# A change to a kernel

A Trainium2 kernel in Tile. Each change is traced through the code before it is run; then its result is given, and at the end why.

## The inputs

From the reference program:

~~~python
D_MODEL = 1024
BATCH = 1
SEQ = 512
DEPTH = 2
HG_HEADS = 4
HG_DK = 128
HG_DV = 128
HG_CHUNK = 64
HG_QK = HG_HEADS * HG_DK
HG_W = HG_HEADS * HG_DV
SG_GROUPS = 4
SG_CHUNK = 128
SG_W = 512
SG_GW = SG_W // SG_GROUPS
AT_QHEADS = 8
AT_KVHEADS = 2
AT_HD = 64
AT_WINDOW = 128
AT_BLOCK = 128
AT_W = AT_QHEADS * AT_HD
AT_KVW = AT_KVHEADS * AT_HD
ROPE_THETA = 10000.0
N_BRANCH = 3
EPS = 1e-6
N_IN = 3 * HG_QK + 2 * HG_W + 3 * SG_W + 2 * AT_W + 2 * AT_KVW + N_BRANCH * D_MODEL
kernel_name = 'hybrid_hgrn2_gmlp_swa_gated_block'
_drawn_inputs = setup_inputs
def setup_inputs(seed: int = 0) -> dict:
    key = jax.random.key(seed)
    ks = jax.random.split(key, 16)
    f32 = jnp.float32
    nrm = lambda k, shape, scale: jax.random.normal(k, shape, f32) * scale
    return {
        'x': jax.random.normal(ks[0], (BATCH, SEQ, D_MODEL), f32),
        'w_in': nrm(ks[1], (DEPTH, D_MODEL, N_IN), D_MODEL ** -0.5),
        'norm_gain': 1.0 + nrm(ks[2], (DEPTH, D_MODEL), 0.02),
        'lb_logits': nrm(ks[3], (DEPTH, 2 * HG_QK), 1.0),
        'hg_norm_gain': 1.0 + nrm(ks[4], (DEPTH, HG_HEADS, HG_DV), 0.02),
        'sg_ln_gain': 1.0 + nrm(ks[5], (DEPTH, SG_W), 0.02),
        'sg_ln_bias': nrm(ks[6], (DEPTH, SG_W), 0.02),
        'w_spatial': nrm(ks[7], (DEPTH, SG_GROUPS, SG_CHUNK, SG_CHUNK), SG_CHUNK ** -0.5),
        'b_spatial': 1.0 + nrm(ks[8], (DEPTH, SG_GROUPS, SG_CHUNK), 0.02),
        'q_norm_gain': 1.0 + nrm(ks[9], (DEPTH, AT_HD), 0.02),
        'k_norm_gain': 1.0 + nrm(ks[10], (DEPTH, AT_HD), 0.02),
        'sink_logits': nrm(ks[11], (DEPTH, AT_QHEADS), 0.5),
        'w_branch_a': nrm(ks[12], (DEPTH, HG_W, D_MODEL), HG_W ** -0.5),
        'w_branch_b': nrm(ks[13], (DEPTH, SG_W, D_MODEL), SG_W ** -0.5),
        'w_branch_c': nrm(ks[14], (DEPTH, AT_W, D_MODEL), AT_W ** -0.5),
        'w_out': nrm(ks[15], (DEPTH, D_MODEL, D_MODEL), D_MODEL ** -0.5),
    }
def setup_inputs(seed=0):
    import zlib
    import numpy as np
    out = dict(_drawn_inputs(seed))
    spreads = {}
    factors = {'hg_norm_gain': 6.476,
     'sg_ln_gain': 8.0,
     'sg_ln_bias': 8.0,
     'b_spatial': 8.0,
     'q_norm_gain': 8.0,
     'k_norm_gain': 8.0,
     'sink_logits': 8.0}
    for name, (base, spread) in spreads.items():
        noise = np.random.default_rng([zlib.crc32(name.encode()), seed]).standard_normal(out[name].shape)
        drawn = base * np.exp(spread * noise) if base else spread * noise
        out[name] = __import__('jax').numpy.asarray(drawn.astype(out[name].dtype))
    for name, factor in factors.items():
        out[name] = (out[name] * factor).astype(out[name].dtype)
    return out
~~~

## The kernel

This version passes the check below.

~~~python
import numpy as np
import concourse.bass as bass
from concourse import mybir
from concourse.masks import make_identity
F32 = mybir.dt.float32
F32R = mybir.dt.float32r
I32 = mybir.dt.int32
AF = mybir.ActivationFunctionType
ALU = mybir.AluOpType
AX = mybir.AxisListType.X
PSUM = bass.MemoryType.PSUM
P = 128
D = 1024
T = 512
L = 2
NT = T // P
KT = D // P
H = 4
EPS = 1e-6
NEG = -3.0e38
GC1 = 0.044715
GC2 = 2.0 * 0.7978845608028654
C_QA, C_FF, C_FB, C_IA, C_ZA = 0, 512, 1024, 1536, 2048
C_UB, C_VB, C_ZB = 2560, 3072, 3584
C_QC, C_KV, C_ZC = 4096, 4608, 4864
C_GA, C_GB, C_GC = 5376, 6400, 7424
R_LNG, R_LNB, R_BS, R_GQ, R_GQS, R_GK, R_GKS, R_SINK, R_LEN = 0, 512, 1024, 1536, 1600, 1664, 1728, 1792, 1800
V_LB, V_HG, V_LEN = 0, 16, 24
def weight_plan():
    plan = []
    def nat(c):
        plan.append(("n", c, 0))
        plan.append(("n", c, 1))
    for c in (C_QC, C_QC + 256):
        nat(c)
    for g in range(2):
        plan.append(("z", g))
    nat(C_KV)
    for g in range(2, 4):
        plan.append(("z", g))
    for c in (C_IA, C_IA + 256):
        nat(c)
    for h in range(H):
        for c in (C_QA, C_FF, C_FB, C_ZA):
            plan.append(("t", c + P * h))
    for br, cg in ((2, C_GC), (0, C_GA), (1, C_GB)):
        if br == 0:
            nat(C_VB)
            nat(C_VB + 256)
            for g in range(4):
                plan.append(("t", C_UB + P * g))
                plan.append(("t", C_ZB + P * g))
        for j in range(KT):
            plan.append(("t", cg + P * j))
            if j % 2 == 0:
                plan.append(("b", br, j))
    for u in range(4):
        plan.append(("o", u, 0))
        plan.append(("o", u, 1))
    return plan
PLAN = weight_plan()
NW = len(PLAN)
def pack_weights(w_in, wa, wb, wc, wo):
    out = np.empty((L * NW, P, 1024), w_in.dtype)
    for l in range(L):
        wi = w_in[l].reshape(KT, P, -1)
        wcp = wc[l].reshape(2, 4, 64, D).transpose(1, 0, 2, 3)
        br = [w.reshape(4, P, D) for w in (wa[l], wb[l], wcp)]
        w2 = wo[l].reshape(KT, P, D)
        for i, it in enumerate(PLAN):
            if it[0] == "t":
                blk = wi[:, :, it[1] : it[1] + P]
            elif it[0] == "z":
                g = C_ZC + it[1] * 64
                blk = np.concatenate([wi[:, :, g : g + 64], wi[:, :, g + 256 : g + 320]], axis=2)
            elif it[0] == "n":
                blk = wi[4 * it[2] : 4 * it[2] + 4, :, it[1] : it[1] + 256]
            elif it[0] == "b":
                w = br[it[1]]
                j = it[2]
                blk = np.concatenate([w[:, :, j * P : (j + 1) * P], w[:, :, (j + 1) * P : (j + 2) * P]], axis=0)
            else:
                blk = w2[4 * it[2] : 4 * it[2] + 4, :, it[1] * 256 : it[1] * 256 + 256]
            out[l * NW + i] = blk.transpose(1, 0, 2).reshape(P, 1024)
    return out
def custom(tile, off, dims):
    a = tile[:]
    return bass.AP(a.tensor, a.offset + off, [list(a.ap[0])] + [list(d) for d in dims])
def hybrid_kernel(tc, x, wpk, brow, gainb, pvec, wsp, trig, amask, imask, out):
    nc = tc.nc
    from contextlib import ExitStack
    with ExitStack() as es:
        cp = es.enter_context(tc.tile_pool(name="const", bufs=1))
        wp = es.enter_context(tc.tile_pool(name="wts", bufs=4))
        sb = es.enter_context(tc.tile_pool(name="work", bufs=2))
        pp = es.enter_context(tc.tile_pool(name="psum", bufs=3, space=PSUM))
        dp = es.enter_context(tc.tile_pool(name="spill", bufs=1, space=bass.MemoryType.DRAM))
        build(nc, tc, cp, wp, sb, pp, dp, x, wpk, brow, gainb, pvec, wsp, trig, amask, imask, out)
N_RAW, N_HI, N_LO = 4, 4, 4
N_M4, N_T2, N_PM, N_PS = 19, 8, 3, 5
def build(nc, tc, cp, wp, sb, pp, dp, x, wpk, brow, gainb, pvec, wsp, trig, amask, imask, out):
    V, S, G, E = nc.vector, nc.scalar, nc.gpsimd, nc.tensor
    cnt = [0]
    def nm(s):
        cnt[0] += 1
        return f"{s}_{cnt[0]}"
    def m4(shape=(P, 1024), dt=F32):
        return sb.tile(list(shape), dt, name=nm("m4"), tag="m4", bufs=N_M4)
    def t2(shape=(P, 512), dt=F32):
        return sb.tile(list(shape), dt, name=nm("t2"), tag="t2", bufs=N_T2)
    def small(n):
        return sb.tile([P, n], F32, name=nm("sm"), tag="small", bufs=24)
    def ps_main(shape=(P, 512)):
        return pp.tile(list(shape), F32, name=nm("pm"), tag="pm", bufs=N_PM)
    def ps_side(shape=(P, 512), dt=F32):
        return pp.tile(list(shape), dt, name=nm("ps"), tag="ps", bufs=N_PS)
    wstate = {"loaded": 0, "conv": 0}
    raws, his, los = {}, {}, {}
    def w_load_to(i):
        while wstate["loaded"] < min(i, L * NW):
            k = wstate["loaded"]
            t = wp.tile([P, 1024], F32, name=nm("wr"), tag="wr", bufs=N_RAW)
            pin(nc.sync.dma_start(t, wpk[k]))
            raws[k] = t
            wstate["loaded"] += 1
    def w_conv_to(i, order=None):
        while wstate["conv"] < min(i, L * NW):
            k = wstate["conv"]
            w_load_to(k + 1)
            r = raws.pop(k)
            hi = wp.tile([P, 1024], F32R, name=nm("wh"), tag="wh", bufs=N_HI)
            lo = wp.tile([P, 1024], F32R, name=nm("wl"), tag="wl", bufs=N_LO)
            split(r, hi, lo, order)
            his[k], los[k] = hi, lo
            wstate["conv"] += 1
    def split(src, hi_dst, lo_dst, order=None):
        a = S.copy(hi_dst, src)
        b = V.tensor_tensor(lo_dst, src, hi_dst.bitcast(F32), ALU.subtract)
        if order is not None:
            order(a)
            order(b)
    pin = tc.keep_in_program_order
    wi = [0]
    def w_next():
        i = wi[0]
        wi[0] += 1
        w_conv_to(i + 1)
        return his[i], los[i]
    def w_ahead(n):
        w_conv_to(wi[0] + n)
        w_load_to(wi[0] + n + N_RAW)
    def x_tile(src, tb):
        t = m4()
        pin(nc.sync.dma_start(t, src[tb * P : (tb + 1) * P, :]))
        return t
    def load_gain(l):
        t = m4()
        pin(nc.sync.dma_start(t, gainb[l].partition_broadcast(P)))
        return t
    xt = [x_tile(x, 0)]
    w_load_to(1)
    gain = load_gain(0)
    w_load_to(2)
    xt += [x_tile(x, tb) for tb in range(1, NT)]
    x1 = dp.tile([T, D], F32, name="x1")
    touch = small(1)
    V.memset(touch, 0.0)
    S.activation(touch, touch, AF.Sigmoid)
    ident = cp.tile([P, P], F32, name="ident")
    make_identity(nc, ident)
    identr = cp.tile([P, P], F32R, name="identr")
    V.tensor_copy(identr, ident)
    warm = ps_side()
    for _ in range(32):
        E.matmul(warm[:, :P], ident, ident, start=True, stop=True)
    def rstd(ss, n, scale, eng):
        v, y, a = small(n), small(n), small(n)
        eng.tensor_scalar(v, ss, scale, EPS, ALU.mult, ALU.add)
        eng.tensor_scalar(y.bitcast(I32), v.bitcast(I32), -0.5, float(0x5F3759DF), ALU.mult, ALU.add)
        eng.tensor_scalar_mul(v, v, -0.5)
        for _ in range(3):
            eng.tensor_tensor(a, y, y, ALU.mult)
            eng.tensor_tensor(a, a, v, ALU.mult)
            eng.scalar_tensor_tensor(y, a, 1.5, y, ALU.add, ALU.mult)
        return y
    def rope_row(l):
        rr = cp.tile([P, R_LEN - R_GQ], F32, name=nm("rr"), tag="rr", bufs=1)
        pin(nc.sync.dma_start(rr, brow[l, R_GQ:].partition_broadcast(P)))
        return rr
    def rope_tables(rr):
        tabs = cp.tile([P, 4, NT, 64], F32, name=nm("tabs"), tag="tabs", bufs=1)
        for i, sc in enumerate((0.125, 0.125, 1.0, 1.0)):
            gb = rr[:, 64 * i : 64 * i + 64].unsqueeze(1).broadcast_to((P, NT, 64))
            pin(V.scalar_tensor_tensor(tabs[:, i], trg[:, i % 2], sc, gb, ALU.mult, ALU.mult))
        return tabs
    def gate_consts(l, eng):
        br = cp.tile([P, R_GQ], F32, name=nm("br"), tag="br", bufs=1)
        eng.dma_start(br, brow[l, :R_GQ].partition_broadcast(P))
        ws = cp.tile([P, 4, P], F32, name=nm("ws"), tag="ws", bufs=1)
        eng.dma_start(ws, wsp[l])
        return br, ws
    class Prelude:
        def __init__(self, gain):
            self.gain = gain
            self.xs = {}
            self.r = {}
            self.hth = sb.tile([P, KT, T], F32R, name=nm("hth"), tag="hth", bufs=1)
            self.htl = sb.tile([P, KT, T], F32R, name=nm("htl"), tag="htl", bufs=1)
        def stats(self, tbs, eng, order=None):
            n = len(tbs)
            ss = small(n)
            for i, tb in enumerate(tbs):
                self.xs[tb] = m4()
                a = S.activation(self.xs[tb], xt[tb], AF.Square, accum_out=ss[:, i : i + 1])
                if order is not None:
                    order(a)
            r = rstd(ss, n, 1.0 / D, eng)
            for i, tb in enumerate(tbs):
                self.r[tb] = r[:, i : i + 1]
        def scale(self, tbs):
            for tb in tbs:
                V.scalar_tensor_tensor(self.xs[tb], xt[tb], self.r[tb], self.gain, ALU.mult, ALU.mult)
        def turn(self, tb, order=None):
            for half in range(2):
                pt = ps_side((P, 4, P))
                for k in range(4):
                    kk = half * 4 + k
                    E.transpose(pt[:, k, :], self.xs[tb][:, kk * P : (kk + 1) * P], ident)
                ks, ts = slice(4 * half, 4 * half + 4), slice(tb * P, (tb + 1) * P)
                split(pt, self.hth[:, ks, ts], self.htl[:, ks, ts], order)
    pre = Prelude(gain)
    pre.stats([0], V, pin)
    w_conv_to(1, pin)
    pre.scale([0])
    w_conv_to(2, pin)
    pre.stats([1], V, pin)
    pre.turn(0, pin)
    pre.scale([1])
    w_conv_to(3, pin)
    pre.turn(1, pin)
    w_conv_to(4, pin)
    pre.stats([2, 3], V, pin)
    trg = cp.tile([P, 2, NT, 64], F32, name="trg")
    pin(nc.sync.dma_start(trg, trig))
    rr = rope_row(0)
    w_load_to(N_RAW)
    am = cp.tile([P, 3 * P], F32, name="am")
    nc.sync.dma_start(am, amask)
    im = cp.tile([P, 5, 32], I32, name="im")
    nc.sync.dma_start(im, imask)
    pvc = cp.tile([P, V_LEN], F32, name="pvc")
    nc.sync.dma_start(pvc, pvec)
    lb = cp.tile([P, L, 8], F32, name="lb")
    oml = cp.tile([P, L, 8], F32, name="oml")
    def lower_bounds():
        lg = pvc[:, V_LB : V_LB + 16].rearrange("p (l c) -> p l c", l=L)
        mx = small(8)
        V.tensor_tensor(mx, lg[:, 0, :], lg[:, 1, :], ALU.max)
        ex = cp.tile([P, L, 8], F32, name="ex")
        for l in range(L):
            V.tensor_tensor(ex[:, l, :], lg[:, l, :], mx, ALU.subtract)
        S.activation(ex, ex, AF.Exp)
        den = small(8)
        V.tensor_tensor(den, ex[:, 0, :], ex[:, 1, :], ALU.add)
        rden = small(8)
        V.reciprocal(rden, den)
        for l in range(L):
            V.tensor_tensor(ex[:, l, :], ex[:, l, :], rden, ALU.mult)
        V.tensor_tensor(lb[:, 0, :], ex[:, 0, :], ex[:, 0, :], ALU.subtract)
        cs = small(8)
        V.tensor_tensor(cs, ex[:, 0, :], ex[:, 1, :], ALU.add)
        V.tensor_tensor(lb[:, 1, :], cs, ex[:, 0, :], ALU.subtract)
        V.tensor_scalar_max(lb, lb, 0.0)
        V.tensor_scalar(oml, lb, -1.0, 1.0, ALU.mult, ALU.add)
    def nat_pair(units, hth, htl, pair, mid=None):
        po = ps_main((P, 2, 256))
        for k in range(2):
            if k == 1 and mid is not None:
                mid()
            tb = 2 * pair + k
            n = 0
            for kt in range(8):
                wh, wl = units[kt // 4]
                o = (kt % 4) * 256
                lh = hth(kt, tb)
                ll = htl(kt, tb)
                for a, b in ((lh, wh), (ll, wh), (lh, wl)):
                    E.matmul(po[:, k, :], a, b[:, o : o + 256], start=n == 0, stop=n == 23)
                    n += 1
        return po
    def t_block(wh, wl, o, mvh, mvl, nk, mid=None):
        po = ps_main()
        n = 0
        for kt in range(nk):
            if kt == nk // 2 and mid is not None:
                mid()
            a = wh[:, o + kt * P : o + (kt + 1) * P]
            b = wl[:, o + kt * P : o + (kt + 1) * P]
            for s, m in ((a, mvh(kt)), (a, mvl(kt)), (b, mvh(kt))):
                E.matmul(po, s, m, start=n == 0, stop=n == 3 * nk - 1)
                n += 1
        return po
    sides = []
    credit = [0.0]
    turn = [0]
    WIDTH = 2
    def step(waiting):
        act = [g for g in sides[:WIDTH] if g not in waiting]
        if not act:
            return None
        turn[0] += 1
        g = act[turn[0] % len(act)]
        try:
            c = next(g)
        except StopIteration:
            sides.remove(g)
            return 0.0
        if c is None:
            waiting.append(g)
            return 0.0
        return c
    def advance(us):
        credit[0] += us
        waiting = []
        while sides and credit[0] > 0:
            c = step(waiting)
            if c is None:
                break
            credit[0] -= c
        credit[0] = min(credit[0], 2.0 * us if sides else 0.0)
    def flush(upto=()):
        while sides and (not upto or any(u in sides for u in upto)):
            step([])
        credit[0] = min(credit[0], 0.0)
    for l in range(L):
        hth, htl = pre.hth, pre.htl
        hg = pvc[:, V_HG + 4 * l : V_HG + 4 * l + 4]
        def hnat(t):
            return lambda kt, tb: t[:, kt, tb * P : (tb + 1) * P]
        def htok(t):
            return lambda kt: t[:, kt, :]
        hN = (hnat(hth), hnat(htl))
        hT = (htok(hth), htok(htl))
        def yget(ts):
            return lambda kt: ts[kt // 2][:, kt % 2, :]
        def ytiles():
            return [m4((P, 2, T), F32R) for _ in range(2)], [m4((P, 2, T), F32R) for _ in range(2)]
        def between(us, extra):
            if extra is not None:
                extra()
            advance(us)
        def nat_units(handlers, us, mids=()):
            n = len(handlers)
            u = []
            for pair in range(2):
                for i in range(n):
                    if pair == 0:
                        u.append((w_next(), w_next()))
                    extra = mids[i] if pair == 0 and i < len(mids) else None
                    po = nat_pair(u[i], *hN, pair, lambda: between(us, extra))
                    if pair == 1:
                        w_ahead(i + 1)
                    handlers[i](pair, po)
                    advance(us)
        def main_t():
            po = t_block(*w_next(), 0, *hT, KT, lambda: advance(2.6))
            w_ahead(1)
            return po
        qt = [None] * NT
        ktt = []
        vC = t2((P, NT, P))
        def norm_rope(src, nh, it, pair):
            w = 2 * nh * 64
            s4 = src.rearrange("p b (h d) -> p b h d", d=64)
            sq, a, b = t2(), t2(), t2()
            S.activation(sq[:, :w].rearrange("p (b n) -> p b n", b=2), src, AF.Square)
            a4 = a[:, :w].rearrange("p (b h d) -> p b h d", b=2, d=64)
            b4 = b[:, :w].rearrange("p (b h d) -> p b h d", b=2, d=64)
            tC = tabs[0][:, it, 2 * pair : 2 * pair + 2, :].unsqueeze(2).broadcast_to((P, 2, nh, 64))
            tS = tabs[0][:, it + 1, 2 * pair : 2 * pair + 2, :].unsqueeze(2).broadcast_to((P, 2, nh, 64))
            V.tensor_tensor(a4, s4, tC, ALU.mult)
            V.tensor_tensor(b4[:, :, :, 0:32], s4[:, :, :, 32:64], tS[:, :, :, 0:32], ALU.mult)
            V.tensor_tensor(b4[:, :, :, 32:64], s4[:, :, :, 0:32], tS[:, :, :, 32:64], ALU.mult)
            ss = small(2 * nh)
            V.tensor_reduce(ss, sq[:, :w].rearrange("p (h d) -> p h d", d=64), AX, ALU.add)
            V.tensor_tensor(a[:, :w], a[:, :w], b[:, :w], ALU.add)
            r = rstd(ss, 2 * nh, 1.0 / 64, V)
            return a[:, :w].rearrange("p (h d) -> p h d", d=64), r.unsqueeze(2).broadcast_to((P, 2 * nh, 64))
        def rope_q(u, pair, po):
            q8, r = norm_rope(po, 4, 0, pair)
            yield 3.0
            yield None
            V.tensor_tensor(q8, q8, r, ALU.mult)
            qn = m4((P, 8, P), F32R)
            split(q8, qn[:, :, 0:64], qn[:, :, 64:128])
            yield None
            yield None
            yield None
            yield None
            yield None
            yield None
            for k in range(2):
                tb = 2 * pair + k
                if qt[tb] is None:
                    qt[tb] = m4((P, 8, P), F32R)
                pt = ps_side((P, 4, P), F32R)
                for i in range(4):
                    E.transpose(pt[:, i, :], qn[:, 4 * k + i, :], identr)
                S.copy(qt[tb][:, 4 * u : 4 * u + 4, :], pt.bitcast(F32))
            yield 0.5
        def rope_k(pair, po):
            S.copy(vC[:, 2 * pair : 2 * pair + 2, :], po[:, :, 128:256])
            k4, r = norm_rope(po[:, :, 0:128], 2, 2, pair)
            yield 1.5
            yield None
            V.tensor_tensor(k4, k4, r, ALU.mult)
            k8 = k4.unsqueeze(2).broadcast_to((P, 4, 2, 64))
            kn = m4((P, 2, 4, 2, 64), F32R)
            split(k8, kn[:, 0], kn[:, 1])
            yield None
            yield None
            if not ktt:
                ktt.extend((m4((P, 2, T), F32R), m4((P, 2, T), F32R)))
            for hl in range(2):
                pt = ps_side((P, 4, P), F32R)
                for i in range(4):
                    E.transpose(pt[:, i, :], kn[:, hl, i].rearrange("p a d -> p (a d)"), identr)
                dst = ktt[hl][:, :, 2 * pair * P : 2 * (pair + 1) * P].rearrange("p h (b t) -> p b h t", b=2)
                S.copy(dst, pt.bitcast(F32).rearrange("p (b h) t -> p b h t", b=2))
            yield 0.5
        def begin(g):
            next(g)
            sides.append(g)
        def do_q(u):
            return lambda pair, po: begin(rope_q(u, pair, po))
        def do_kv(pair, po):
            begin(rope_k(pair, po))
        def attention(qb):
            k0, k1 = max(qb - 1, 0), min(qb + 2, NT)
            nkb = k1 - k0
            nk = nkb * P
            off = (k0 - qb + 1) * P
            rc, dn, mxs, m, esk = small(8), small(8), small(8), small(8), small(8)
            sms = []
            for h in range(8):
                g = h // 4
                if h % 2 == 0:
                    sm2 = m4((P, 2, nk))
                sms.append(sm2[:, h % 2, :])
                sp = ps_side()
                E.matmul(sp[:, :nk], qt[qb][:, h, :], ktt[0][:, g, k0 * P : k1 * P], start=True, stop=False)
                E.matmul(sp[:, :nk], qt[qb][:, h, :], ktt[1][:, g, k0 * P : k1 * P], start=False, stop=True)
                V.tensor_tensor_reduce(
                    sms[h], sp[:, :nk], am[:, off : off + nk], 1.0, NEG, ALU.add, ALU.max, mxs[:, h : h + 1]
                )
                yield 0.5
                if h == 3:
                    yield None
            V.tensor_tensor(m, mxs, sink, ALU.max)
            V.tensor_tensor(esk, sink, m, ALU.subtract)
            V.tensor_scalar_mul(m, m, -1.0)
            for h in range(8):
                S.activation(sms[h], sms[h], AF.Exp, bias=m[:, h : h + 1], accum_out=dn[:, h : h + 1])
            S.activation(esk, esk, AF.Exp)
            V.tensor_tensor(dn, dn, esk, ALU.add)
            V.reciprocal(rc, dn)
            yield 0.5
            yield None
            for h in range(8):
                V.tensor_scalar_mul(sms[h], sms[h], rc[:, h : h + 1])
            yield 2.0
            yield None
            po = ps_side((P, 4, P))
            pes = {}
            for kb in range(nkb + 1):
                if kb < nkb:
                    for g in range(2):
                        pt = ps_side((P, 4, P))
                        for i in range(4):
                            E.transpose(pt[:, i, :], sms[4 * g + i][:, kb * P : (kb + 1) * P], ident)
                        pes[kb, g] = t2((P, 4, P))
                        S.copy(pes[kb, g], pt)
                if kb > 0:
                    for g in range(2):
                        E.matmul(
                            po[64 * g : 64 * g + 64],
                            vC[:, k0 + kb - 1, 64 * g : 64 * g + 64],
                            pes[kb - 1, g],
                            start=kb == 1,
                            stop=kb == nkb,
                            tile_position=(0, 64 * g),
                        )
                yield 0.0
                yield None
            o = t2((P, 4, P))
            qs = slice(qb * P, (qb + 1) * P)
            for i in range(2):
                V.tensor_tensor(o[:, 2 * i : 2 * i + 2], po[:, 2 * i : 2 * i + 2], szc[i][:, :, qs], ALU.mult)
                split(o[:, 2 * i : 2 * i + 2], yCh[i][:, :, qs], yCl[i][:, :, qs])
            yield 1.5
        def rest_of_prelude():
            for tb in (2, 3):
                pre.turn(tb)
        def second_half():
            pre.scale([2, 3])
            tabs.append(rope_tables(rr))
        tabs = []
        sink = rr[:, R_SINK - R_GQ : R_SINK - R_GQ + 8]
        nat_units([do_q(0), do_q(1)], 2.6, (second_half, rest_of_prelude))
        szc = [m4((P, 2, T)) for _ in range(2)]
        for g in range(4):
            if g == 2:
                nat_units([do_kv], 2.6)
                if l == 0:
                    lower_bounds()
            po = main_t()
            sg = t2()
            S.activation(sg, po, AF.Sigmoid)
            V.tensor_tensor(szc[g // 2][:, g % 2, :], po, sg, ALU.mult)
            advance(2.6)
        flush()
        yCh, yCl = ytiles()
        att = [attention(qb) for qb in range(NT)]
        sides.extend(att)
        vA = [m4((P, 2, 512)) for _ in range(2)]
        def do_ia(u):
            def f(pair, po):
                S.copy(vA[pair][:, :, u * 256 : (u + 1) * 256], po)
            return f
        nat_units([do_ia(0), do_ia(1)], 2.6)
        yAh, yAl = ytiles()
        br, ws = gate_consts(l, nc.sync)
        def gates(po, d, h, ff, kd):
            sf, sk = t2(), t2()
            S.activation(sf, po, AF.Sigmoid)
            S.activation(sk, po, AF.Sigmoid, scale=-1.0)
            c = 4 * d + h
            o, b = oml[:, l, c : c + 1], lb[:, l, c : c + 1]
            V.tensor_scalar(ff[:, 1 - d, :], sf, o, b, ALU.mult, ALU.add)
            V.tensor_scalar_mul(kd[:, d, :], sk, o)
        def gla(h, q, ff, kd, sz):
            ksum = t2()
            V.tensor_tensor(ksum, kd[:, 0, :], kd[:, 1, :], ALU.add)
            qd = m4((P, 2, T))
            V.tensor_tensor(qd, ff, q.unsqueeze(1).broadcast_to((P, 2, T)), ALU.mult)
            cb = ps_side((P, 4, 4, 32))
            pc = sb.tile([P, 4, 32], F32, name=nm("pc"), tag="pc", bufs=2)
            pm = m4((P, 4, 256))
            def q_op(t0, m):
                if m < 32:
                    return custom(qd, t0, ([2 * m, 16 // m], [T + m, 2], [1, m]))
                return qd[:, (t0 // m) & 1, t0 : t0 + min(m, P)]
            def k_mix(m):
                kx = t2()
                S.copy(
                    kx.rearrange("p (g b m) -> p g b m", b=2, m=m), custom(kd, 0, ([2 * m, nb // 2], [T + m, 2], [1, m]))
                )
                return kx
            def k_op(t0, m):
                return kd[:, (t0 // m) & 1, t0 : t0 + min(m, P)]
            def compact(slot, kk, qq):
                for j in range(16):
                    p0 = 32 * (j % 4)
                    E.matmul(
                        cb[p0 : p0 + 32, slot, j // 4, :], kk(32 * j), qq(32 * j),
                        start=True, stop=True, tile_position=(0, p0),
                    )
            def diag_dst(off, n):
                return custom(pm, off, ([512, 2], [384, 2], [1, n]))
            m, lvl, nb = 1, 0, T
            kx = k_mix(m)
            yield 1.5
            yield None
            compact(0, lambda t: ksum[:, t : t + 32], lambda t: q[:, t : t + 32])
            V.tensor_copy(pc, cb[:, 0])
            while m < 256:
                if m <= 8:
                    slot = (lvl + 1) % 4
                    compact(slot, lambda t: kx[:, t : t + 32], lambda t: q_op(t, m))
                    V.copy_predicated(pc, im[:, lvl, :].unsqueeze(1).broadcast_to((P, 4, 32)), cb[:, slot])
                elif m <= 32:
                    if m == 16:
                        dg = ps_side((P, 4, P))
                    for j in range(16):
                        jq = j if m == 16 else j ^ 1
                        p0, f0 = 32 * (j % 4), 32 * (jq % 4)
                        E.matmul(
                            dg[p0 : p0 + 32, j // 4, f0 : f0 + 32],
                            kx[:, 32 * j : 32 * j + 32] if m == 16 else k_op(32 * j, m),
                            q_op(32 * jq, m),
                            start=True, stop=True, tile_position=(0, p0),
                        )
                elif m == 64:
                    for j in range(8):
                        p0, f0 = 64 * (j % 2), 64 * ((j ^ 1) % 2)
                        E.matmul(
                            dg[p0 : p0 + 64, j // 2, f0 : f0 + 64], k_op(64 * j, m), q_op(64 * (j ^ 1), m),
                            start=True, stop=True, tile_position=(0, p0),
                        )
                    S.copy(diag_dst(0, P), dg.rearrange("p (a b) t -> p a b t", a=2))
                    for qu in range(4):
                        pr = slice(32 * qu, 32 * qu + 32)
                        V.copy_predicated(
                            diag_dst(32 * qu, 32)[pr],
                            im[pr, 4, :].unsqueeze(1).unsqueeze(1).broadcast_to((32, 2, 2, 32)),
                            pc[pr].rearrange("p (a b) t -> p a b t", a=2),
                        )
                else:
                    l128 = ps_side((P, 4, P))
                    for c in range(4):
                        E.matmul(l128[:, c, :], k_op(P * c, m), q_op(P * (c ^ 1), m), start=True, stop=True)
                    S.copy(
                        custom(pm, 128, ([512, 2], [128, 2], [1, P])), l128.rearrange("p (a b) t -> p a b t", a=2)
                    )
                ng = nb // 2
                fv = ff.rearrange("p s (g b) -> p s g b", b=2)
                for side in range(2):
                    for t, d in ((qd, side), (kd, 1 - side)):
                        v = t[:, side, :].rearrange("p (g b m) -> p g b m", b=2, m=m)[:, :, side, :]
                        f = fv[:, d, :, 1 - side]
                        V.tensor_tensor(v, v, f.unsqueeze(2).broadcast_to((P, ng, m)), ALU.mult)
                if m < 128:
                    ffn = sb.tile([P, 2, ng], F32, name=nm("f2"), tag="f2", bufs=2)
                    V.tensor_tensor(ffn, fv[:, :, :, 0], fv[:, :, :, 1], ALU.mult)
                    ff = ffn
                m *= 2
                nb //= 2
                lvl += 1
                if m <= 16:
                    kx = k_mix(m)
                yield 1.8
                yield None
            kt = ps_side((P, 4, P))
            for c in range(4):
                E.transpose(kt[:, c, :], k_op(P * c, m), ident)
            kts = t2((P, 4, P))
            S.copy(kts, kt)
            yield None
            st = ps_side((P, 2, P))
            for hf in range(2):
                for c in range(2):
                    E.matmul(
                        st[:, hf, :], kts[:, 2 * hf + c, :], vA[hf][:, c, h * P : (h + 1) * P], start=c == 0, stop=c == 1
                    )
            sts = t2((P, 2, P))
            S.copy(sts, st)
            yield None
            po = ps_side((P, 4, P))
            for t in range(4):
                hf = t // 2
                for c in range(2):
                    E.matmul(
                        po[:, t, :],
                        pm[:, 2 * hf + c, (t % 2) * P : (t % 2 + 1) * P],
                        vA[hf][:, c, h * P : (h + 1) * P],
                        start=c == 0,
                        stop=False,
                    )
                E.matmul(po[:, t, :], q_op(P * t, m), sts[:, 1 - hf, :], start=False, stop=True)
            y = t2((P, 4, P))
            S.activation(y, po, AF.Square)
            ss = small(4)
            V.tensor_reduce(ss, y, AX, ALU.add)
            r = rstd(ss, 4, 1.0 / P, V)
            yield 0.7
            yield None
            yield None
            V.tensor_tensor(y, po, r.unsqueeze(2).broadcast_to((P, 4, P)), ALU.mult)
            yield 0.7
            yield None
            pt = ps_side()
            for t in range(4):
                E.transpose(pt[:, t * P : (t + 1) * P], y[:, t, :], ident)
            yf = t2()
            V.tensor_tensor(yf, pt, sz, ALU.mult)
            split(yf, yAh[h // 2][:, h % 2, :], yAl[h // 2][:, h % 2, :])
            yield 1.5
        glas = []
        for h in range(H):
            po = main_t()
            q = sb.tile([P, T], F32, name=nm("q"), tag="q", bufs=2)
            S.copy(q, po)
            advance(2.6)
            ff, kd = m4((P, 2, T)), m4((P, 2, T))
            for d in range(2):
                po = main_t()
                gates(po, d, h, ff, kd)
                advance(2.6)
            po = main_t()
            sz = sb.tile([P, T], F32, name=nm("sz"), tag="sz", bufs=2)
            S.activation(sz, po, AF.Sigmoid)
            V.scalar_tensor_tensor(sz, po, hg[:, h : h + 1], sz, ALU.mult, ALU.mult)
            g = gla(h, q, ff, kd, sz)
            glas.append(g)
            sides.append(g)
            advance(2.6)
        acc = []
        def merge(yh, yl, fn):
            pend = None
            for j in range(KT):
                po = main_t()
                sg = t2()
                S.activation(sg, po, AF.Sigmoid)
                if j % 2 == 0:
                    pend = w_next()
                advance(2.6)
                po = t_block(*pend, (j % 2) * 512, yget(yh), yget(yl), 4)
                w_ahead(1)
                fn(j, po, sg)
                advance(2.6)
        def acc_c(j, po, sg):
            if j % 2 == 0:
                acc.append(m4((P, 2, T)))
            V.tensor_tensor(acc[j // 2][:, j % 2, :], po, sg, ALU.mult)
        def acc_a(j, po, sg):
            V.tensor_tensor(sg, po, sg, ALU.mult)
            a = acc[j // 2][:, j % 2, :]
            V.tensor_tensor(a, a, sg, ALU.add)
        flush(att)
        merge(yCh, yCl, acc_c)
        vg = [m4((P, 2, 512)) for _ in range(2)]
        uz = []
        yBh, yBl = ytiles()
        def gelu(po, dst, tmp):
            S.activation(tmp, po, AF.Square)
            V.tensor_scalar(tmp, tmp, GC1, 1.0, ALU.mult, ALU.add)
            V.tensor_tensor(tmp, po, tmp, ALU.mult)
            S.activation(tmp, tmp, AF.Sigmoid, scale=GC2)
            V.tensor_tensor(dst, po, tmp, ALU.mult)
        def do_vb(u):
            def f(pair, po):
                tmp = t2((P, 2, 256))
                gelu(po, vg[pair][:, :, u * 256 : (u + 1) * 256], tmp)
            return f
        nat_units([do_vb(0), do_vb(1)], 2.6)
        def ln_v():
            mv = small(8)
            mv2 = mv.rearrange("p (n c) -> p n c", c=2)
            for n in range(NT):
                st = small(6)
                V.bn_stats(st, vg[n // 2][:, n % 2, :])
                V.bn_aggr(mv2[:, n, :], st)
            r = rstd(mv2[:, :, 1], NT, 1.0, V)
            yield 2.5
            yield None
            for n in range(NT):
                v = vg[n // 2][:, n % 2, :]
                V.tensor_scalar(v, v, mv2[:, n, 0:1], r[:, n : n + 1], ALU.subtract, ALU.mult)
                V.tensor_tensor(v, v, br[:, R_LNG : R_LNG + 512], ALU.mult)
                V.tensor_tensor(v, v, br[:, R_LNB : R_LNB + 512], ALU.add)
                yield 1.5
        def spatial(g):
            po = ps_side((P, 4, P))
            for n in range(NT):
                E.matmul(po[:, n, :], vg[n // 2][:, n % 2, g * P : (g + 1) * P], ws[:, g, :], start=True, stop=True)
            y = t2((P, 4, P))
            bs = br[:, R_BS + g * P : R_BS + (g + 1) * P].unsqueeze(1).broadcast_to((P, 4, P))
            V.tensor_tensor(y, po, bs, ALU.add)
            yf = y.rearrange("p n t -> p (n t)")
            u = uz[g // 2][:, g % 2, :]
            V.tensor_tensor(yf, yf, u, ALU.mult)
            split(yf, yBh[g // 2][:, g % 2, :], yBl[g // 2][:, g % 2, :])
            yield 2.0
        lnv = ln_v()
        sides.append(lnv)
        spat = []
        for g in range(4):
            if g % 2 == 0:
                uz.append(m4((P, 2, T)))
            po = main_t()
            u = uz[g // 2][:, g % 2, :]
            tmp = t2()
            gelu(po, u, tmp)
            advance(2.6)
            po = main_t()
            tmp = t2()
            S.activation(tmp, po, AF.Sigmoid)
            V.tensor_tensor(tmp, po, tmp, ALU.mult)
            V.tensor_tensor(u, u, tmp, ALU.mult)
            advance(2.6)
        flush([lnv] + glas)
        for g in range(4):
            sides.append(spatial(g))
        merge(yAh, yAl, acc_a)
        flush()
        mgh, mgl = [], []
        def acc_b(j, po, sg):
            if j % 2 == 0:
                mgh.append(m4((P, 2, T), F32R))
                mgl.append(m4((P, 2, T), F32R))
            V.tensor_tensor(sg, po, sg, ALU.mult)
            a = acc[j // 2][:, j % 2, :]
            V.tensor_tensor(a, a, sg, ALU.add)
            split(a, mgh[j // 2][:, j % 2, :], mgl[j // 2][:, j % 2, :])
        merge(yBh, yBl, acc_b)
        def mnat(ts):
            return lambda kt, tb: ts[kt // 2][:, kt % 2, tb * P : (tb + 1) * P]
        xt = [x_tile(x if l == 0 else x1, tb) for tb in range(NT)]
        more = l + 1 < L
        if more:
            rr = rope_row(l + 1)
            pre = Prelude(load_gain(l + 1))
        mN = (mnat(mgh), mnat(mgl))
        def out_pair(un, u, pair, mid=None):
            po = nat_pair(un, *mN, pair, mid)
            for k in range(2):
                tb = 2 * pair + k
                xv = xt[tb][:, u * 256 : (u + 1) * 256]
                V.tensor_tensor(xv, xv, po[:, k, :], ALU.add)
                if not more:
                    S.dma_start(out[tb * P : (tb + 1) * P, u * 256 : (u + 1) * 256], xv)
                elif u == 3:
                    S.dma_start(x1[tb * P : (tb + 1) * P, :], xt[tb])
            if more and u == 3:
                pre.stats([2 * pair, 2 * pair + 1], V)
        for u in range(2):
            un = (w_next(), w_next())
            out_pair(un, u, 0)
            out_pair(un, u, 1)
            w_ahead(2)
        un = [(w_next(), w_next()) for _ in range(2)]
        out_pair(un[0], 2, 0)
        out_pair(un[1], 3, 0)
        out_pair(un[0], 2, 1, (lambda: pre.scale([0, 1])) if more else None)
        w_ahead(1)
        def first_turns():
            pre.turn(0)
            pre.turn(1)
        out_pair(un[1], 3, 1, first_turns if more else None)
        w_ahead(2)
def host_arrays(inputs):
    a = {k: np.asarray(v) for k, v in inputs.items()}
    ct = np.ascontiguousarray
    f = a["x"].dtype
    arrays = {}
    arrays["x"] = ct(a["x"].reshape(T, D))
    arrays["wpk"] = pack_weights(a["w_in"], a["w_branch_a"], a["w_branch_b"], a["w_branch_c"], a["w_out"])
    def swap(g):
        return np.concatenate([g[:, 32:], g[:, :32]], axis=1)
    qg, kg = a["q_norm_gain"], a["k_norm_gain"]
    arrays["brow"] = ct(
        np.concatenate(
            [
                a["sg_ln_gain"],
                a["sg_ln_bias"],
                a["b_spatial"].reshape(L, 512),
                qg,
                swap(qg),
                kg,
                swap(kg),
                a["sink_logits"],
            ],
            axis=1,
        )
    )
    arrays["gainb"] = ct(a["norm_gain"])
    lbl = a["lb_logits"].reshape(L, 8, P).transpose(2, 0, 1).reshape(P, 16)
    hgt = a["hg_norm_gain"].transpose(2, 0, 1).reshape(P, 8)
    arrays["pvec"] = ct(np.concatenate([lbl, hgt], axis=1))
    arrays["wsp"] = ct(a["w_spatial"].transpose(0, 3, 1, 2))
    half = 32
    inv = (10000.0 ** (-np.arange(half, dtype=np.float64) / half)).astype(np.float32)
    ang = np.arange(T, dtype=np.float32)[:, None] * inv[None, :]
    c = np.cos(ang.astype(np.float64)).astype(np.float32)
    s = np.sin(ang.astype(np.float64)).astype(np.float32)
    cc = np.concatenate([c, c], axis=1).reshape(NT, P, 64).transpose(1, 0, 2)
    sn = np.concatenate([-s, s], axis=1).reshape(NT, P, 64).transpose(1, 0, 2)
    arrays["trig"] = ct(np.stack([cc, sn], axis=1))
    qi, ki = np.arange(P)[:, None], np.arange(P)[None, :]
    arrays["amask"] = ct(
        np.concatenate(
            [np.where(ki >= qi, 0.0, NEG), np.zeros((P, P)), np.where(ki <= qi, 0.0, NEG)], axis=1
        ).astype(np.float32)
    )
    si, ti = (np.arange(P) % 32)[:, None], np.arange(32)[None, :]
    xr = si ^ ti
    masks = [(xr >= m) & (xr < 2 * m) for m in (1, 2, 4, 8)] + [xr < 16]
    arrays["imask"] = ct(np.stack(masks, axis=1).astype(np.int32))
    assert arrays["x"].dtype == f
    return arrays
NAMES = ["x", "wpk", "brow", "gainb", "pvec", "wsp", "trig", "amask", "imask"]
def kernel(**inputs):
    import concourse.bacc as bacc
    import concourse.tile as tile
    from concourse.bass_utils import run_bass_kernel_spmd
    arrays = host_arrays(inputs)
    nc = bacc.Bacc("TRN2", target_bir_lowering=False, num_devices=1)
    args = [
        nc.dram_tensor(f"in_{n}", arrays[n].shape, mybir.dt.from_np(arrays[n].dtype), kind="ExternalInput").ap()
        for n in NAMES
    ]
    out = nc.dram_tensor("out_0_dram", (T, D), F32, kind="ExternalOutput").ap()
    with tile.TileContext(nc) as tc:
        hybrid_kernel(tc, *args, out)
    r = run_bass_kernel_spmd(nc, [{f"in_{n}": arrays[n] for n in NAMES}], core_ids=[0])
    return r.results[0]["out_0_dram"].reshape(1, T, D)
~~~

## The check

Each version is built for the chip and then run in the instruction-level simulator with its race detector on. The run must end, and the outputs must be finite and agree with the reference within bounds. A version can fail by a data race, a semaphore race, a deadlock, NaN or inf, wrong values, a read of memory that it has not written, or a refusal by the build. The simulator fills memory that was never written with NaN and refuses most reads of bytes that still belong to an earlier tile. Tile gives a tile its slot at its first write; tiles of one tag take their slots in the order in which the code first writes them, while other ready work may be reordered; a deadlock over slots is found when the kernel is built.

## Change 1, to the kernel above

~~~diff
--- before.py
+++ after.py
@@ -173,25 +173,25 @@
     warm = ps_side()
     for _ in range(32):
         E.matmul(warm[:, :P], ident, ident, start=True, stop=True)
-    def rstd(ss, n, scale, eng):
+    def rstd(ss, n, scale, eng, order=lambda ins: None):
         v, y, a = small(n), small(n), small(n)
-        eng.tensor_scalar(v, ss, scale, EPS, ALU.mult, ALU.add)
-        eng.tensor_scalar(y.bitcast(I32), v.bitcast(I32), -0.5, float(0x5F3759DF), ALU.mult, ALU.add)
-        eng.tensor_scalar_mul(v, v, -0.5)
+        order(eng.tensor_scalar(v, ss, scale, EPS, ALU.mult, ALU.add))
+        order(eng.tensor_scalar(y.bitcast(I32), v.bitcast(I32), -0.5, float(0x5F3759DF), ALU.mult, ALU.add))
+        order(eng.tensor_scalar_mul(v, v, -0.5))
         for _ in range(3):
-            eng.tensor_tensor(a, y, y, ALU.mult)
-            eng.tensor_tensor(a, a, v, ALU.mult)
-            eng.scalar_tensor_tensor(y, a, 1.5, y, ALU.add, ALU.mult)
+            order(eng.tensor_tensor(a, y, y, ALU.mult))
+            order(eng.tensor_tensor(a, a, v, ALU.mult))
+            order(eng.scalar_tensor_tensor(y, a, 1.5, y, ALU.add, ALU.mult))
         return y
     def rope_row(l):
         rr = cp.tile([P, R_LEN - R_GQ], F32, name=nm("rr"), tag="rr", bufs=1)
         pin(nc.sync.dma_start(rr, brow[l, R_GQ:].partition_broadcast(P)))
         return rr
-    def rope_tables(rr):
+    def rope_tables(rr, order=lambda ins: None):
         tabs = cp.tile([P, 4, NT, 64], F32, name=nm("tabs"), tag="tabs", bufs=1)
         for i, sc in enumerate((0.125, 0.125, 1.0, 1.0)):
             gb = rr[:, 64 * i : 64 * i + 64].unsqueeze(1).broadcast_to((P, NT, 64))
-            pin(V.scalar_tensor_tensor(tabs[:, i], trg[:, i % 2], sc, gb, ALU.mult, ALU.mult))
+            order(V.scalar_tensor_tensor(tabs[:, i], trg[:, i % 2], sc, gb, ALU.mult, ALU.mult))
         return tabs
     def gate_consts(l, eng):
         br = cp.tile([P, R_GQ], F32, name=nm("br"), tag="br", bufs=1)
@@ -206,7 +206,7 @@
             self.r = {}
             self.hth = sb.tile([P, KT, T], F32R, name=nm("hth"), tag="hth", bufs=1)
             self.htl = sb.tile([P, KT, T], F32R, name=nm("htl"), tag="htl", bufs=1)
-        def stats(self, tbs, eng, order=None):
+        def stats(self, tbs, eng, order=None, order2=lambda ins: None):
             n = len(tbs)
             ss = small(n)
             for i, tb in enumerate(tbs):
@@ -214,12 +214,12 @@
                 a = S.activation(self.xs[tb], xt[tb], AF.Square, accum_out=ss[:, i : i + 1])
                 if order is not None:
                     order(a)
-            r = rstd(ss, n, 1.0 / D, eng)
+            r = rstd(ss, n, 1.0 / D, eng, order2)
             for i, tb in enumerate(tbs):
                 self.r[tb] = r[:, i : i + 1]
-        def scale(self, tbs):
+        def scale(self, tbs, order=lambda ins: None):
             for tb in tbs:
-                V.scalar_tensor_tensor(self.xs[tb], xt[tb], self.r[tb], self.gain, ALU.mult, ALU.mult)
+                order(V.scalar_tensor_tensor(self.xs[tb], xt[tb], self.r[tb], self.gain, ALU.mult, ALU.mult))
         def turn(self, tb, order=None):
             for half in range(2):
                 pt = ps_side((P, 4, P))
@@ -332,7 +332,9 @@
         while sides and (not upto or any(u in sides for u in upto)):
             step([])
         credit[0] = min(credit[0], 0.0)
+    tabs = []
     for l in range(L):
+        more = l + 1 < L
         hth, htl = pre.hth, pre.htl
         hg = pvc[:, V_HG + 4 * l : V_HG + 4 * l + 4]
         def hnat(t):
@@ -470,6 +472,7 @@
                 V.tensor_scalar_mul(sms[h], sms[h], rc[:, h : h + 1])
             yield 2.0
             yield None
+            yield None
             po = ps_side((P, 4, P))
             pes = {}
             for kb in range(nkb + 1):
@@ -502,9 +505,9 @@
             for tb in (2, 3):
                 pre.turn(tb)
         def second_half():
-            pre.scale([2, 3])
-            tabs.append(rope_tables(rr))
-        tabs = []
+            pre.scale([2, 3], pin)
+            if not tabs:
+                tabs.append(rope_tables(rr, pin))
         sink = rr[:, R_SINK - R_GQ : R_SINK - R_GQ + 8]
         nat_units([do_q(0), do_q(1)], 2.6, (second_half, rest_of_prelude))
         szc = [m4((P, 2, T)) for _ in range(2)]
@@ -763,6 +766,9 @@
             yield 2.0
         lnv = ln_v()
         sides.append(lnv)
+        if more:
+            rr = rope_row(l + 1)
+            tabs[0] = rope_tables(rr)
         spat = []
         for g in range(4):
             if g % 2 == 0:
@@ -796,9 +802,7 @@
         def mnat(ts):
             return lambda kt, tb: ts[kt // 2][:, kt % 2, tb * P : (tb + 1) * P]
         xt = [x_tile(x if l == 0 else x1, tb) for tb in range(NT)]
-        more = l + 1 < L
         if more:
-            rr = rope_row(l + 1)
             pre = Prelude(load_gain(l + 1))
         mN = (mnat(mgh), mnat(mgl))
         def out_pair(un, u, pair, mid=None):
@@ -806,13 +810,13 @@
             for k in range(2):
                 tb = 2 * pair + k
                 xv = xt[tb][:, u * 256 : (u + 1) * 256]
-                V.tensor_tensor(xv, xv, po[:, k, :], ALU.add)
+                pin(V.tensor_tensor(xv, xv, po[:, k, :], ALU.add))
                 if not more:
                     S.dma_start(out[tb * P : (tb + 1) * P, u * 256 : (u + 1) * 256], xv)
                 elif u == 3:
                     S.dma_start(x1[tb * P : (tb + 1) * P, :], xt[tb])
             if more and u == 3:
-                pre.stats([2 * pair, 2 * pair + 1], V)
+                pre.stats([2 * pair, 2 * pair + 1], V, None, pin)
         for u in range(2):
             un = (w_next(), w_next())
             out_pair(un, u, 0)
@@ -821,7 +825,7 @@
         un = [(w_next(), w_next()) for _ in range(2)]
         out_pair(un[0], 2, 0)
         out_pair(un[1], 3, 0)
-        out_pair(un[0], 2, 1, (lambda: pre.scale([0, 1])) if more else None)
+        out_pair(un[0], 2, 1, (lambda: pre.scale([0, 1], pin)) if more else None)
         w_ahead(1)
         def first_turns():
             pre.turn(0)
~~~

### Trace

1. The diff, in order.
- `rstd` takes `order` and passes every Vector instruction through it. Tiles `v, y, a` (tag `small`) are unchanged.
- `rope_tables` takes `order` in place of a fixed `pin`. It writes tag `tabs`, bufs 1.
- `stats` takes `order2` for `rstd`, and `scale` takes `order`.
- `tabs = []` and `more` move: `tabs` before the layer loop, `more` to its top.
- `attention` gains one `yield None` after the scaling by `rc`.
- `second_half` pins `scale`, and builds tables only if `tabs` is empty.
- After `sides.append(lnv)`, layer 0 runs `rr = rope_row(l + 1)` and `tabs[0] = rope_tables(rr)`. The old `rope_row` call before `Prelude(load_gain(l + 1))` goes.
- In `out_pair`, the residual adds, the `rstd` of `stats` and `scale([0, 1])` become pinned.

2. Names and return values. `pin`, `small` and `m4` exist before use. The default `lambda ins: None` accepts any value. `pin` already received the results of `V.scalar_tensor_tensor` and `nc.sync.dma_start`, and `split` passes on the result of `V.tensor_tensor`. `V.tensor_scalar` and `V.tensor_scalar_mul` are new in that role; their return value is not printed and nothing shown suggests that it differs. `pre.stats([0], V, pin)` leaves `order2` at the no-op, so the startup `rstd` is unpinned as before. `pre.stats([...], V, None, pin)` has `order` None, which `if order is not None` handles.

3. Does layer 0 read `tabs[0]` before it exists? `nat_units` calls `mids[0]`, which is `second_half`, inside the first `nat_pair` at `k == 1`. The handler `do_q(0)` runs afterwards and reaches `norm_rope`. With `tabs` empty, the append runs first. The tables are written from `trg` and `rr`, both loaded before the loop. Closed.

4. Does layer 1 get layer 1's tables? In layer 0 the list element is replaced by `tabs[0] = rope_tables(rr)`, where `rr` is `brow[1, R_GQ:]`. In layer 1 the test `if not tabs` is false, so that tile stays. `norm_rope` looks up `tabs[0]` when it is called, so it takes the new tile. On the last layer `more` is false and nothing is reloaded. The values match the former version.

5. Is the old `rr` still wanted when the new DMA takes its only slot? Its readers are layer 0's `rope_tables` and, through `sink`, `V.tensor_tensor(m, mxs, sink, ALU.max)` and the `esk` subtraction. All four attentions are exhausted by `flush(att)`, which stands before `merge(yCh, yCl, acc_c)`, and the move comes after `do_vb`. Every reader is thus recorded earlier, so the overwrite waits for them and none of them waits for it. In layer 1, `sink = rr[...]` is evaluated afresh on the new tile.

6. The same question for `tabs`. Readers are the `tC` and `tS` products of `rope_q` and `rope_k`; `begin` runs them up to the first `yield` in the handlers, so all are recorded before `yCh, yCl = ytiles()`. New writes take the slot after those reads. The new `scalar_tensor_tensor` has SBUF inputs of 128 partitions starting at partition 0, so start quadrants agree.

7. Can the pinned `rr` DMA stall the sync queue for ever? Weight loads recorded after it must follow it. It needs attention's sink reads, which use ktt, qt and PSUM from earlier weights, not later ones. No cycle. `br` and `ws` use other slots and are untouched.

8. Can the new pins conflict with dependencies? In the output part the pinned program order is x loads, residual adds, `rstd` of tiles 0 and 1, adds of `out_pair(un[0], 2, 1)`, and so on. `scale([0, 1], pin)` is recorded in the mid hook of that pair, after `stats([0, 1])` wrote `self.r` in `out_pair(un[1], 3, 0)`. Its inputs `xt[0]`, `xt[1]` had their last add in that call. Each pinned instruction depends only on earlier ones. For the first layer, `second_half` pins `scale([2, 3])` after `stats([2, 3])`, and then the tables. Consistent.

9. `small` lifetimes. The extra `yield None` stands after the last read of `rc`, so the five smalls of an attention are not held longer. Two attentions hold 10 of 24; a `gla` adds 4 for its `ss` and `rstd`. There is room.

10. The extra `yield None` shifts trips; does it alter slot demand? With credit 2.6 per `advance`, attentions 0 and 1 spend advances 1 to 2 on heads 0 to 3, 3 to 4 on heads 4 to 7, 5 on scaling, 6 on the wait. The former version ran kb 0 at advance 7; now that is 8. Attention 0 has nkb 2 and ends at 11 in place of 10; attention 1 has nkb 3 and ends at 12. Both gain the same wait, so their offset stays.

11. Against the main stream: `nat_units` makes 8 advances, and head 0's `ff, kd` are first written after advance 11. Before, attentions 2 and 3 had started 6 `sms` tiles by then; now 2. Once both catch up, the list of `m4` tiles is the same in both versions: qt[3], ktt 2, szc 2, yC 4, vA 2, ff and kd 2, sms 4 and 2, which is 19 of `N_M4 = 19`. The next `sm2` of attention 3 must wait for a release in either version, with the same relative order of the `ps` requests of the two attentions. This hand total says the pool is tight, and that program order alone does not settle the former build either; the added wait does not enlarge the total.

12. Next main request: head 1's `ff, kd` after advance 19. Attention 2 makes its last transposes (kb 2) near advance 18 now, 16 before, so its four `sms` precede that request still. Near the end, `gla` 0 starts about two advances later. Head 2's `sz` (bufs 2) now precedes the last read of head 0's `sz` in program order; main PSUM `pm` holds one such bank while two others rotate. With vA 2, yC 4, two glas at kd, qd, pm, heads 2 and 3 at 2 each, and yA 2, the sum is 18. It fits.

13. PSUM and `po` of attention. The extra wait stands before `po = ps_side(...)` and its first write is at kb 1, so the bank is held no longer. The two column groups write partitions 0 to 63 and 64 to 127, different quadrants, with `start=kb == 1` as before.

14. Weighing. Values and lifetimes of `rr` and `tabs` close, that of `rr` through `flush(att)`; pins follow program order. The riskiest new access is the early overwrite of the single `rr` slot, closed by `flush(att)`. The residual doubt is a slot deadlock at build from the shifted attention trips, where the total is tight but not raised. The forecast is a pass.

Verdict before the run: it passes the check (chance of passing: 77 in 100).

### Result

The version deadlocked.

~~~text
DeadlockException: Deadlock detected!
Tile br_1047_6853 (needed by I-6854, InstDMACopy from kernel.py::198) is waiting for a slot of tag 'br' of pool 'const' (bufs=1); all of that tag's slots are held by br_233_1409.
Tile ws_1048_6855 (needed by I-6856, InstDMACopy from kernel.py::200) is waiting for a slot of tag 'ws' of pool 'const' (bufs=1); all of that tag's slots are held by ws_234_1411.
Tile f2_377_2214 (needed by I-2215, InstTensorTensor from kernel.py::627) is waiting for a slot of tag 'f2' of pool 'work' (bufs=2); all of that tag's slots are held by f2_373_2137, f2_375_2190.
Tile pm_424_2571 (needed by I-2572, InstMatmult from kernel.py::300) is waiting for a slot of tag 'pm' of pool 'psum' (bufs=3); all of that tag's slots are held by pm_387_2282, pm_400_2386, pm_417_2507.
Tile sz_422_2557 (needed by I-2558, InstActivation from kernel.py::694) is waiting for a slot of tag 'sz' of pool 'work' (bufs=2); all of that tag's slots are held by sz_308_1754, sz_365_2104.
Tile wh_475_2941 (needed by I-2943, InstTensorCopy from kernel.py::137) is waiting for a slot of tag 'wh' of pool 'wts' (bufs=4); all of that tag's slots are held by wh_419_2551, wh_435_2621, wh_454_2762, wh_464_2850.
Tile wr_477_2945 (needed by I-2946, InstDMACopy from kernel.py::123) is waiting for a slot of tag 'wr' of pool 'wts' (bufs=4); all of that tag's slots are held by wr_421_2555, wr_437_2625, wr_456_2766, wr_466_2854.
If the tiles on a line above must be live at the same time, raise bufs= for their tag or give some of them another tag.
  line 897, in kernel: with tile.TileContext(nc) as tc:
~~~

## Trying a fix

The `f2` line is the root. The ids fit this reading: `f2_373` is `gla` 0's `ffn` from m = 16, `f2_375` is `gla` 1's first, and `f2_377` is `gla` 0's from m = 32. Writing `f2_377` reads `f2_373`, so `gla` 0 needs old and new together while `gla` 1 keeps `f2_375` for m = 2: three tiles, `bufs=2`. The extra `yield None` in `attention` starts `gla` 0 later, while `gla` 1 still starts when appended after `sz_365`; they now overlap, five trips apart. The held `pm` banks and the waits for `wh`, `wr` and `sz_422` likely follow, since later `t2` writes queue behind this chain. Two running `gla`s need a third `f2` slot whatever their offset; adding it keeps the new wait and pins. `pc` needs only one tile per `gla`.

~~~diff
--- before.py
+++ after.py
@@ -624,5 +624,5 @@
                         V.tensor_tensor(v, v, f.unsqueeze(2).broadcast_to((P, ng, m)), ALU.mult)
                 if m < 128:
-                    ffn = sb.tile([P, 2, ng], F32, name=nm("f2"), tag="f2", bufs=2)
+                    ffn = sb.tile([P, 2, ng], F32, name=nm("f2"), tag="f2", bufs=3)
                     V.tensor_tensor(ffn, fv[:, :, :, 0], fv[:, :, :, 1], ALU.mult)
                     ff = ffn
~~~

`WIDTH = 2` lets at most two `gla`s advance together, so three slots cover one kept factor each plus one being written. The slot adds 2048 bytes per partition; the printed tiles come to about 209088 bytes of about 212800, so it should fit. No value changes. The remaining doubt is a second deadlock that this one hid, in `m4`, `t2` or `sz`, from the later start of `gla` 0 or in layer 1; hand counts leave those pools enough room. Chance of passing: 84 in 100.

The patched version passed the check.

The run confirms that a third `f2` slot ends the deadlock and that no second fault stood behind it; the patched version was not run on a chip. It cures the fault for the check, keeps every line of the change and gives up 2048 bytes per partition. "whatever their offset" is too wide: seven trips apart, two slots do. The forecast's 209088 bytes count `f2` at two slots; with the third they are 211136.

## Why change 1 failed

The rule comes from `V.tensor_tensor(ffn, fv[:, :, :, 0], fv[:, :, :, 1], ALU.mult)`: from the second level on, `fv` views the previous `f2` tile, which is released only after the new one is written.

The kernel before the change was protected only by the order in which the code wrote the trips of the two generators. By the count of advances, `gla` 1 then ran seven trips behind `gla` 0. Its first `ffn` came when `gla` 0 was at m = 128, where `if m < 128` makes no new tile.

On a chip. The build stops while the instructions are being ordered, so no program exists and nothing reaches a chip.

The trace in hindsight. Step 12 went wrong. It says "`gla` 0 starts about two advances later", then counts `m4`, `sz` and `pm` and ends "It fits". Tag `f2` was not counted in any step, although `tag="f2", bufs=2` stands in the loop body.

Step 10's "so their offset stays" compares attentions with each other; the offset that matters is between `gla` 0 and `gla` 1. A head makes eight advances: one inside each of four `main_t` calls and one after each. So `gla` 1 is appended eight advances after `gla` 0, whatever the attentions do. `gla` 0 writes seven `f2` tiles, for `m` from 1 to 64, one per trip, so a start two advances later moves its last two writes into head 1's first levels.

Step 11 calls `m4` the tight pool, but the message has no line for `m4`. Step 14 named a slot deadlock as the residual doubt, but laid it to that pool total. The patched version leaves `m4` as it was and passes.

To carry over. When a change adds or moves a `yield` in interleaved generators, recount every small rotating tag inside them, not only the large pools. Where several generators each keep a chain whose new tile is computed from its old one, and the old one is not read again after that, one slot for each chain still running plus one more is enough at any offset; fewer slots can do only where the order of the trips keeps the chains apart.
